# A change to a kernel

A Trainium2 kernel in raw Bass. Each change is traced through the code before it is run; then its result is given, and at the end why.

## The inputs

From the reference program:

~~~python
D_MODEL = 2048
BATCH = 1
SEQ = 256
DEPTH = 2
N_EVEN = (DEPTH + 1) // 2
N_ODD = DEPTH // 2
RMS_EPS = 1e-6
HG_HEADS = 8
HG_KDIM = 128
HG_VDIM = D_MODEL // 2 // HG_HEADS
HG_CHUNK = 64
HG_K_TOTAL = HG_HEADS * HG_KDIM
HG_V_TOTAL = HG_HEADS * HG_VDIM
SB_HEADS = 8
SB_HEAD_DIM = D_MODEL // 2 // SB_HEADS
SB_BLOCK = 128
SB_TOTAL = SB_HEADS * SB_HEAD_DIM
AB_SIZES = (HG_K_TOTAL, HG_K_TOTAL, HG_V_TOTAL, HG_V_TOTAL, SB_TOTAL, SB_TOTAL, SB_TOTAL)
AB_IN_DIM = sum(AB_SIZES)
AB_SPLITS = tuple(int(v) for v in np.cumsum(AB_SIZES)[:-1])
MIX_WIDTH = HG_V_TOTAL + SB_TOTAL
POOL_WINDOWS = (2, 4, 8, 16)
N_POOL_GROUPS = len(POOL_WINDOWS)
POOL_GROUP = D_MODEL // N_POOL_GROUPS
FFN_HIDDEN = -(-8 * D_MODEL // (3 * 256)) * 256
kernel_name = 'hgrn2_stickbreak_pool_hybrid'
_drawn_inputs = setup_inputs
def setup_inputs(seed: int = 0) -> dict:
    key = jax.random.key(seed)
    ks = jax.random.split(key, 14)
    f32 = jnp.float32
    nrm = lambda k, shape, fan_in: jax.random.normal(k, shape, f32) * (fan_in ** -0.5)
    return {
        'x': jax.random.normal(ks[0], (BATCH, SEQ, D_MODEL), f32),
        'mix_norm': 1.0 + 0.02 * jax.random.normal(ks[1], (DEPTH, D_MODEL), f32),
        'ffn_norm': 1.0 + 0.02 * jax.random.normal(ks[2], (DEPTH, D_MODEL), f32),
        'final_norm': 1.0 + 0.02 * jax.random.normal(ks[3], (D_MODEL,), f32),
        'ab_w_in': nrm(ks[4], (N_EVEN, D_MODEL, AB_IN_DIM), D_MODEL),
        'lb_logits': 0.1 * jax.random.normal(ks[5], (N_EVEN + 1, HG_K_TOTAL), f32),
        'hg_out_norm': 1.0 + 0.02 * jax.random.normal(ks[6], (N_EVEN, HG_VDIM), f32),
        'ab_w_out': nrm(ks[7], (N_EVEN, MIX_WIDTH, D_MODEL), MIX_WIDTH),
        'pool_w': nrm(ks[8], (N_ODD, N_POOL_GROUPS, POOL_GROUP, POOL_GROUP), POOL_GROUP),
        'pool_scale': 1.0 + 0.02 * jax.random.normal(ks[9], (N_ODD, D_MODEL), f32),
        'ffn_w_gate': nrm(ks[10], (DEPTH, D_MODEL, FFN_HIDDEN), D_MODEL),
        'ffn_w_up': nrm(ks[11], (DEPTH, D_MODEL, FFN_HIDDEN), D_MODEL),
        'ffn_w_down': nrm(ks[12], (DEPTH, FFN_HIDDEN, D_MODEL), FFN_HIDDEN),
    }
def setup_inputs(seed=0):
    import zlib
    import numpy as np
    out = dict(_drawn_inputs(seed))
    spreads = {}
    factors = {'mix_norm': 2.741,
     'ffn_norm': 3.272,
     'final_norm': 2.939,
     'lb_logits': 8.0,
     'hg_out_norm': 6.301,
     'pool_scale': 4.78}
    for name, (base, spread) in spreads.items():
        noise = np.random.default_rng([zlib.crc32(name.encode()), seed]).standard_normal(out[name].shape)
        drawn = base * np.exp(spread * noise) if base else spread * noise
        out[name] = __import__('jax').numpy.asarray(drawn.astype(out[name].dtype))
    for name, factor in factors.items():
        out[name] = (out[name] * factor).astype(out[name].dtype)
    return out
~~~

## The kernel

This version passes the check below. Parts that the changes do not touch are left out, as marked.

~~~python
from contextlib import ExitStack, contextmanager
from dataclasses import dataclass
import concourse.bass as bass
from concourse import mybir
F32 = mybir.dt.float32
F32R = mybir.dt.float32r
U32 = mybir.dt.uint32
ALU = mybir.AluOpType
ACT = mybir.ActivationFunctionType
AX = mybir.AxisListType
P = 128
TOKENS = 256
# ... lines 13 to 18 left out
RING = 4
AHEAD = 3
COLS = 256
DEPTH = 8
SLOT = DEPTH * COLS
QA, FA, IA, GA, QB, KB, VB = (1024 * n for n in range(7))
UNITS = (3, 2, 2, 2, 2)
WIDE = 512
# ... lines 27 to 52 left out
V_MIX, V_FFN, V_LB, V_HGN, V_ALL = 0, 32, 64, 80, 81
# ... lines 54 to 104 left out
def places():
    free = [(s % RING, s + 1) for s in range(S_FFN0 - RING, S_FFN0)]
    laps, out, s = [S_FFN0 // RING] * RING, {}, S_FFN0
    def take():
        at, lo = free.pop(0)
        laps[at] += 1
        return Place(at, lo, laps[at])
# ... lines 112 to 123 left out
def split_at(t):
    return t % RING if t < S_FFN0 else (t - S_FFN0) % AHEAD
# ... lines 126 to 131 left out
STORES = ((0, 3 * WIDE, D), (2 * WIDE, 3 * WIDE, D))
class Count:
    def __init__(self, base, stride=0, i=0):
        self.base, self.stride, self.i = base, stride, i
    def __add__(self, k):
        return Count(self.base + k, self.stride, self.i)
    def times(self, k):
        return Count(self.base * k, self.stride * k, self.i)
    def lap(self):
        return Count(self.base // RING, self.stride // RING, self.i)
    @property
    def place(self):
        assert self.stride % RING == 0
        return self.base % RING
    @property
    def parity(self):
        assert self.stride % 2 == 0
        return self.base % 2
    @property
    def value(self):
        return self.base + self.i * self.stride if self.stride else self.base
# ... lines 153 to 180 left out
def trunk(nc, x, mix_norm, ffn_norm, final_norm, ab_w_in, lb_logits, hg_out_norm, ab_w_out,
          pool_w, pool_scale, w_gate, w_up, w_down, out):
    with ExitStack() as ctx:
# ... lines 184 to 190 left out
        hi = sb("hi", [P, RING, SLOT], F32R)
        lo = sb("lo", [P, RING, SLOT], F32R)
# ... lines 193 to 195 left out
        ident = sb("ident", [P, P])
        ones = sb("ones", [P, P])
        vecs = sb("vecs", [P, V_ALL])
        rows_in = sb("rows_in", [P, 2 * P])
        vrows = rows_in[:, 0:P]
# ... lines 201 to 214 left out
            return work[:, a:a + 512].rearrange("p (c t) -> p c t", c=2)
        q, k, vT = pair(0), pair(512), pair(1024)
        values = work[:, 1024:2048].rearrange("p (h s v) -> p h s v", h=4, s=2)
        vnat = work[:, 1536:2048].rearrange("p (h s v) -> p h s v", h=2, s=2)
        att = work[:, 2048:2816].rearrange("p (h b t) -> p h b t", h=2, b=3)
        att_sb = work[:, 2048:2816].rearrange("p (h t) -> p h t", h=2)
        att_own = work[:, 2048:2560].rearrange("p (g t) -> p g t", g=4)
        att_cross = work[:, 2560:2816].rearrange("p (h t) -> p h t", h=2)
        W2 = 386
        sg = work[:, 2816:2816 + 772]
        kp = work[:, 3588:3588 + 772]
        cum = work[:, 4360:4360 + 772]
        reset = work[:, 5132:5132 + 772]
        sg2, kp2, reset2 = (a.rearrange("p (h w) -> p h w", h=2) for a in (sg, kp, reset))
        pre, suf, gate = pair(5376), pair(3328), pair(4864)
        xl = [pair(3840), pair(4352)]
        diag = work[:, 2048:2304].rearrange("p (h t) -> p h t", h=2)
        junk = mid[:, 0:4, :, :].rearrange("p a b t -> p (a b t)")
        zt = [work[:, a:a + 1024].rearrange("p (h d) -> p h d", h=2) for a in (0, 1024)]
        g_of = work[:, 0:2048].rearrange("p (u h d) -> p u h d", u=2, h=2)
        c11 = work[:, 6864:7376]
        sig = work[:, 2048:3072].rearrange("p (h d) -> p h d", h=2)
        def sums_view(a):
            return a.rearrange("p (u d h t) -> p u d h t", u=2, d=4, h=2)
        mid_sums = mid[:, 8:16, :, :].rearrange("p k c t -> p (k c t)")
        sums = [[sums_view(mid_sums[:, 2048 * c:2048 * (c + 1)]) for c in range(2)],
                [sums_view(a[:, AHEAD, :]) for a in (hi, lo)]]
        def kept_view(a):
            return work[:, a:a + 1024].rearrange("p (d h t) -> p d h t", d=4, h=2)
        x_kept = [[[kept_view(3072), kept_view(4096)], [kept_view(5120), kept_view(6144)]],
                  [[kept_view(2048), kept_view(3072)], [kept_view(4096), kept_view(5120)]]]
        window = work[:, 5120:6656].rearrange("p (g t) -> p g t", g=GROUPS)
        across = work[:, 3072:5120]
        window_hi = hi[:, AHEAD, 0:GROUPS * 3 * P].rearrange("p (g t) -> p g t", g=GROUPS)
        window_lo = lo[:, AHEAD, 0:GROUPS * P].rearrange("p (g t) -> p g t", g=GROUPS)
        z_halves = [mid[:, 4 * n:4 * n + 4, :, :].rearrange("p k c t -> p (k c t)")
                    .rearrange("p (c h d) -> p c h d", c=2, h=2) for n in range(2)]
# ... lines 252 to 258 stand in the diff
        bank_x, bank_q5, bank_q3, bank_q4 = (aux[:, n, :] for n in range(4))
        bank_q6, bank_p7 = main[:, 0, :], main[:, 1, :]
        x_loaded, raw_loaded = semaphores("x_loaded", 4), semaphores("raw_loaded", RING)
        out_scaled = semaphores("out_scaled", 5)
        last_half = sem("last_half")
        last_added = sem("last_added")
        ident_made = sem("ident_made")
        ones_made = sem("ones_made")
        pads_made = sem("pads_made")
        hi_ready = sem("hi_ready")
        cross_ready = sem("cross_ready")
        row_sq = sem("row_sq")
        row_rms = sem("row_rms")
        vec_T = sem("vec_T")
        vecs_ready = sem("vecs_ready")
        lb_diff = sem("lb_diff")
        lb_ready = sem("lb_ready")
        h_hi = sem("h_hi")
        wt_ready = sem("wt_ready")
        sb_hi = sem("sb_hi")
        sb_sig = sem("sb_sig")
        f_sig = sem("f_sig")
        q_sig = sem("q_sig")
        g_sig = sem("g_sig")
        cross_att = sem("cross_att")
        hg_sq = sem("hg_sq")
        hg_rms = sem("hg_rms")
        hg_hi = sem("hg_hi")
        lo_ready = sem("lo_ready")
        job_emptied = sem("job_emptied")
        row_rstd = sem("row_rstd")
        diag_ready = sem("diag_ready")
        rstd_bc = sem("rstd_bc")
        z_scale_made = sem("z_scale_made")
        divided = sem("divided")
        h_ready = sem("h_ready")
        sb_out = sem("sb_out")
        w_ready = sem("w_ready")
# ... lines 297 to 308 left out
        slot_used = sem("slot_used")
# ... lines 310 to 320 left out
        vec_loaded = sem("vec_loaded")
# ... lines 322 to 342 left out
        hi_first = sem("hi_first")
# ... lines 344 to 347 left out
        def _(sp):
            x_rows = x[0].rearrange("(h p) d -> p h d", p=P)
            def load_x(c):
                sp.dma_start(xn[:, :, WIDE * c:WIDE * (c + 1)], x_rows[:, :, WIDE * c:WIDE * (c + 1)]
                             ).then_inc(x_loaded[c], 16)
            def load(s, src, depth):
                need(sp, lo_ready, s + (1 - RING))
# ... lines 355 to 359 left out
            def wide_rows(w, row, col, depth=4):
                return w[row:row + depth * P, col:col + WIDE].rearrange("(k p) c -> p k c", p=P)
            def first_half(a):
                return raw[:, 0, 1024 * a:1024 * (a + 1)].rearrange("p (k c) -> p k c", k=2)
            sp.dma_start(vrows[V_MIX:V_MIX + 32, :], mix_norm.rearrange("l (t p) -> (l t) p", p=P)
# ... lines 365 to 369 left out
            load(Count(1), wide_rows(ab_w_in[0], WIDE, VB), 4)
            for k in (2, 3):
                load_x(k)
                load(Count(k), wide_rows(ab_w_in[0], WIDE * k, VB), 4)
            for v in range(2):
                if v == 1:
                    for k in range(4):
                        load(Count(S_V[v] + k), wide_rows(ab_w_in[0], WIDE * k, VB + WIDE * v), 4)
# ... lines 378 to 387 left out
            for s0, row in ((S_OUTB, 1024), (S_OUTA, 0)):
                for m in range(4):
                    for i in range(2):
                        load(Count(s0 + 2 * m + i), wide_rows(ab_w_out[0], row + WIDE * i, WIDE * m), 4)
            def place(p, src):
                sp.wait_ge(lo_ready, p.free)
                sp.dma_start(raw[:, p.at, :].rearrange("p (k c) -> p k c", k=4), src).then_inc(raw_loaded[p.at], 16)
            def gate_block(layer, g, k):
                for p, (row, u) in zip(PLACES[g.blocks[k]], ((0, 0), (0, 1), (1, 1), (1, 0))):
                    place(p, wide_rows(w_gate[layer], WIDE * (2 * k + row), WIDE * (g.a + u)))
            def unit(w, s, u):
                for k in range(4):
                    place(PLACES[s + k][0], wide_rows(w, WIDE * k, WIDE * u))
            for layer, groups in enumerate(LAYERS):
# ... lines 402 to 404 left out
                for g in groups:
# ... lines 406 to 411 left out
                    for k in range(2):
                        place(PLACES[g.x + k][0], wide_rows(w_gate[layer], WIDE * (2 * k + 1), WIDE * g.a))
                    unit(w_up[layer], g.ups[1], g.a + 1)
                    for m, (s, _) in enumerate(g.early):
                        place(PLACES[s][0], wide_rows(w_down[layer], WIDE * (g.a - 1), WIDE * m))
                    for s, m, i in g.down:
                        place(PLACES[s][0], wide_rows(w_down[layer], WIDE * (g.a + i), WIDE * m))
                        if g.final and m == 0 and i == 1:
                            sp.wait_ge(slot_used, g.x + 2)
# ... lines 421 to 431 left out
        def _(pool):
            chain = Chain(pool, pool_chain)
            nc.gpsimd.memset(ones[:], 1.0).then_inc(ones_made, 1)
            chain.link(nc.gpsimd.memset(ident[:], 0.0))
# ... lines 436 to 439 left out
            nc.gpsimd.affine_select(out=ident[:], in_=ident[:], compare_op=ALU.not_equal, fill=1.0, base=0,
# ... lines 441 to 463 left out
            pool.wait_ge(slot_used, LAYERS[0][-1].x + 2)
# ... lines 465 to 470 left out
            tiles = ((0, 2 * P), (2 * P, P))
            chain.settle()
            for g in range(GROUPS):
                for at, width in tiles:
# ... lines 475 to 478 left out
            for g, w in enumerate(WINDOWS):
                for at, width in tiles:
                    m = window[:, g, at:at + width]
                    chain.link(nc.gpsimd.affine_select(out=m, in_=m, compare_op=ALU.is_ge, fill=0.0, base=w - 1,
                                                       pattern=[[-1, width]], channel_multiplier=1))
            chain.settle()
            for g in range(GROUPS):
                for at, width in tiles:
                    m = window[:, g, at:at + P]
                    nc.gpsimd.tensor_tensor(m, m, ident[:], ALU.subtract).then_inc(windows_made, 1)
        @block.scalar
        def _(sc):
            def copy(out_, in_):
                return nc.scalar.copy(out_, in_)
            def split(s):
                need(sc, raw_loaded[s.place], (s.lap() + 1).times(16))
                need(sc, slot_used, s + (1 - RING))
                copy(hi[:, s.place, :], raw[:, s.place, :]).then_inc(hi_ready, 1)
            def prepare(t):
                if t in BLOCK_OF:
                    s0, i = BLOCK_OF[t]
                    p = PLACES[s0][SOURCE[i]]
                    if i in SUM_FOR:
                        sc.wait_ge(sum_made, BLOCK_SUMS * block_index(s0) + SUM_FOR[i])
                    else:
                        sc.wait_ge(raw_loaded[p.at], 16 * p.lap)
                else:
                    p = PLACES[t][0]
                    sc.wait_ge(raw_loaded[p.at], 16 * p.lap)
                sc.wait_ge(slot_used, split_free(t))
                copy(hi[:, split_at(t), :], raw[:, p.at, :]).then_inc(hi_ready, 1)
            def take_cross(s, job):
                need(sc, slot_used, s + 1)
                need(sc, job_emptied, job)
                copy(cross, bank(job)[:, :, TOKENS:]).then_inc(cross_ready, 1)
            def sigmoid(out_, in_, scale=1.0):
                return nc.scalar.activation(out_, in_, ACT.Sigmoid, scale=scale)
            def root(out_, in_, scale):
                return nc.scalar.activation(out_, in_, ACT.Sqrt, bias=eps[:, 0:1], scale=scale)
            for src, at, n in ((ffn_norm.rearrange("l (t p) -> (l t) p", p=P), V_FFN, 32),
                               (lb_logits.rearrange("l (t p) -> (l t) p", p=P), V_LB, 16),
# ... lines 520 to 541 stand in the diff
            split(Count(3))
            split(Count(4))
            for h in range(2):
                if h == 0:
                    for c in range(4):
                        sc.wait_ge(x_loaded[c], 16)
                else:
                    sc.wait_ge(row_sq, 1)
                nc.scalar.activation(junk, xn[:, h, :], ACT.Square, accum_out=rows[:, h:h + 1]).then_inc(row_sq, 1)
                split(Count(5 + h))
            sc.wait_ge(ident_made, 1)
            sc.wait_ge(row_sq, 2)
            root(rows, rows, 1.0 / D).then_inc(row_rms, 1)
            sc.wait_ge(lb_diff, 1)
            sigmoid(lbs[:, 0, :], lbs[:, 1, :]).then_inc(lb_ready, 1)
            def sb_after(s):
                for p in range(PAIRS):
                    done = S_QK[p] + 4
                    if s == done:
                        if p == 0:
                            sc.wait_ge(pads_made, 1)
                            sc.wait_ge(z_scale_made, 2)
                        sc.wait_ge(z_done, p + 1)
                        sigmoid(sg2[:, :, 0:P], aux[:, 1:3, 0:P], z_scale[:, 0, 0:1])
                        sigmoid(sg2[:, :, P + 1:W2 - 1], aux[:, 1:3, P:3 * P], z_scale[:, 0, 1:2])
                        sigmoid(kp2[:, :, 0:P], aux[:, 1:3, 0:P], z_scale[:, 1, 0:1])
                        sigmoid(kp2[:, :, P + 1:W2 - 1], aux[:, 1:3, P:3 * P], z_scale[:, 1, 1:2]).then_inc(sb_sig, 1)
                    if s == done + 2:
                        sc.wait_ge(w_T, p + 1)
                        copy(att_sb, aux[:, 1:3, 0:3 * P]).then_inc(wt_ready, 1)
                    if s == done + 3:
                        sc.wait_ge(sb_pv, p + 1)
                        copy(mid[:, 8 + 2 * p:10 + 2 * p, 0, :], aux[:, 3, :].rearrange("p (h t) -> p h t", h=2)
                             ).then_inc(sb_hi, 1)
            for v in range(2):
                for c in range(4):
                    if v == 1 or c == 3:
                        split(Count(S_V[v] + c + RING))
# ... lines 580 to 601 left out
            def hg_last(p, j):
                if j == 0:
                    need(sc, level_done, p.times(LEVELS + 1) + (LEVELS + 1))
                    copy(att_cross, aux[:, 2, 0:2 * P].rearrange("p (h t) -> p h t", h=2)).then_inc(cross_att, 1)
# ... lines 606 to 612 left out
                if j == 3:
                    need(sc, hg_o, p + 1)
                    copy(mid[:, tiles_of(p), 0, :], xl[0]).then_inc(hg_hi, 1)
# ... lines 616 to 622 left out
            def take_hi(k, dst, gain, o=None):
                sc.wait_ge(turned, k + 1)
                if gain is None:
                    o = aux[:, 2:4, :] if o is None else o
                    copy(dst, o.rearrange("p b (d t) -> p (b d) t", t=TOKENS)).then_inc(turn_hi, 1)
                    return
                for d in range(4):
                    ins = nc.scalar.mul(dst[:, d, :], aux[:, 2 + d // 2, (d % 2) * TOKENS:(d % 2 + 1) * TOKENS],
                                        vecs[:, gain + d:gain + d + 1])
# ... lines 632 to 636 left out
            def square(norm, m):
                for h in range(2):
                    need(sc, sq_done, 8 * (norm - 1) + 2 * m + h)
                    nc.scalar.activation(squares, xn[:, h, WIDE * m:WIDE * (m + 1)], ACT.Square,
# ... lines 641 to 644 left out
            def keep_x(k, m, gain, layer):
                sc.wait_ge(turned, k + 1)
                kept = x_kept[layer][m // 2][m % 2]
                for d in range(4):
                    ins = nc.scalar.mul(kept[:, d].rearrange("p h t -> p (h t)"),
                                        aux[:, 2 + d // 2, (d % 2) * TOKENS:(d % 2 + 1) * TOKENS],
                                        vecs[:, gain + 4 * m + d:gain + 4 * m + d + 1])
                ins.then_inc(x_copied, 1)
                sc.wait_ge(x_copied, 4 * layer + m + 1)
                copy(act[:, 4 * m:4 * m + 4, 0, :], kept.rearrange("p d h t -> p d (h t)")).then_inc(turn_hi, 1)
            def sums_hi(layer, k):
                sc.wait_ge(a_sums, 2 * layer + k + 1)
                for u in range(2):
                    ins = copy(sums[k][0][:, u].rearrange("p d h t -> p (d h t)"),
# ... lines 659 to 663 left out
            for j in range(8):
# ... lines 665 to 671 left out
                elif j > 0:
                    keep_x(T_OUT + j // 2 - 1, j // 2 - 1, V_FFN, 0)
# ... lines 674 to 676 left out
            def unit_out(s, bank_, norm, used):
                sc.wait_ge(slot_used, s + 1)
                for h in range(2):
                    squash(sig[:, h, :], bank_[:, h, :], norm, h, used)
            def keep_up(s, g, norm):
                sc.wait_ge(slot_used, s + 1)
# ... lines 683 to 686 left out
            def start_of_layer(layer, b):
                if layer == 0:
                    if b == 0:
                        row_root(N_FFN0)
                        keep_x(T_OUT + 3, 3, V_FFN, 0)
                else:
                    if b == 0:
                        keep_x(T_MIX + 2, 2, V_FFN + DT, 1)
                        sc.wait_ge(x_mixed, GROUPS)
                        square(N_FFN1, GROUPS - 1)
                    if b == 1:
                        keep_x(T_MIX + 3, 3, V_FFN + DT, 1)
# ... lines 699 to 703 left out
            for layer, groups in enumerate(LAYERS):
                norm = (N_FFN0, N_FFN1)[layer]
                if layer == 1:
                    for g in range(GROUPS):
# ... lines 708 to 711 left out
                        copy(z_halves[g % 2][:, 0], zt[g % 2]).then_inc(z_hi, 1)
                        if g == 0:
                            take_x(T_POOL + 3, 3, V_MIX + DT)
                        else:
                            if g > 1:
                                keep_x(T_MIX + g - 2, g - 2, V_FFN + DT, 1)
# ... lines 718 to 731 left out
                for g in groups:
                    if g.first:
                        for b in range(8):
                            s = g.slot + b
                            if b == 3:
                                sc.wait_ge(row_rstd, 2 * layer + 2)
                                sc.wait_ge(a_ready, 2 * layer + 1)
                                unit_out(s, bank_a, norm, 3 * g.pair)
# ... lines 740 to 750 left out
                    for i in range(BLOCK):
                        s = g.blocks[1] + i
                        if i == 0:
                            sc.wait_ge(slot_used, s + 1)
                            copy(c11, bank_x).then_inc(p1_kept, 1)
# ... lines 756 to 765 left out
                    for n, (s, m, i) in enumerate(g.down):
# ... lines 767 to 772 left out
                        if g.final and layer == 0 and n == 6:
                            sc.wait_ge(windows_made, 2 * GROUPS)
                            copy(window_hi, window).then_inc(window_split, 1)
# ... lines 776 to 778 left out
            for h in range(2):
                sc.wait_ge(last_added, h + 1)
                sc.wait_ge(sq_done, 8 * (N_FINAL - 1) + 6 + h)
                nc.scalar.activation(squares, xn[:, h, 3 * WIDE:], ACT.Square,
# ... lines 783 to 787 left out
            nc.scalar.mul(xn[:, 1, 0:2 * WIDE], xn[:, 1, 0:2 * WIDE],
                          norms[:, N_FINAL, 1:2]).then_inc(out_scaled[4], 1)
            sc.wait_ge(out_scaled[4], 1)
            sc.dma_start(out[0, P:2 * P, 0:2 * WIDE], xn[:, 1, 0:2 * WIDE]).then_inc(out_stored, 16)
        @block.vector
        def _(ve):
# ... lines 794 to 796 left out
                return V.tensor_tensor(out_, a, b, ALU.mult)
            def split(s):
                need(ve, hi_ready, s + 1)
                V.tensor_tensor(lo[:, s.place, :], raw[:, s.place, :], hi[:, s.place, :].bitcast(F32),
                                ALU.subtract).then_inc(lo_ready, 1)
            def prepare(t):
                ve.wait_ge(hi_ready, t + 1)
                s0, i = BLOCK_OF.get(t, (t, 0))
                at = [p.at for p in PLACES[s0]]
                src = raw[:, at[SOURCE[i]], :]
                V.tensor_tensor(lo[:, split_at(t), :], src, hi[:, split_at(t), :].bitcast(F32), ALU.subtract
                                ).then_inc(lo_ready, 1)
                if t not in BLOCK_OF:
                    return
                def add(a, b):
                    V.tensor_tensor(raw[:, at[a], :], raw[:, at[a], :], raw[:, at[b], :], ALU.add
                                    ).then_inc(sum_made, 1)
                def loaded(n):
                    ve.wait_ge(raw_loaded[at[n]], 16 * PLACES[s0][n].lap)
                if i == 0:
                    loaded(1)
                    add(0, 1)
                    loaded(2)
                    add(1, 2)
                if i == 1:
                    add(0, 2)
                if i == 2:
                    loaded(3)
                    ve.wait_ge(sum_made, BLOCK_SUMS * block_index(s0) + 3)
                    add(3, 0)
            def empty(out_, s, job, crosses):
                need(ve, cross_ready, crosses + 1)
                V.tensor_tensor(out_, bank(job)[:, :, 0:TOKENS], cross, ALU.add).then_inc(job_emptied, 1)
            def divide(a, job):
                need(ve, job_emptied, job + 1)
                mul(a, a, rstd2).then_inc(divided, 1)
            def add_residual(s, bank_, m):
# ... lines 834 to 854 stand in the diff
            h_lo(3)
            split(Count(3))
            split(Count(4))
            split(Count(5))
            ve.wait_ge(vecs_ready, 2)
            V.tensor_tensor(lbs[:, 1, :], vecs[:, V_LB:V_LB + HEADS], vecs[:, V_LB + HEADS:V_LB + 2 * HEADS],
                            ALU.subtract).then_inc(lb_diff, 1)
            ve.wait_ge(row_rms, 1)
            V.reciprocal(rows, rows).then_inc(row_rstd, 1)
            ve.wait_ge(row_rstd, 1)
            for h in range(2):
                V.tensor_scalar(diag[:, h, :], ident[:], rows[:, h:h + 1], None, ALU.mult).then_inc(diag_ready, 1)
            for n, sign in enumerate((1.0, -1.0)):
                V.tensor_scalar(z_scale[:, n, :], rows, sign * float(P) ** -0.5, None, ALU.mult
                                ).then_inc(z_scale_made, 1)
            def sb_after(s):
                for p in range(PAIRS):
                    done = S_QK[p] + 4
                    if s == done:
                        ve.wait_ge(sb_sig, p + 1)
                        for at in (0, P + 1 + P):
                            a, b = kp2[:, :, at:at + P], sg2[:, :, at:at + P]
                            chain.link(V.tensor_tensor(a, a, tri[:, 1:2, :].to_broadcast((P, 2, P)), ALU.max))
                            chain.link(V.tensor_tensor(b, b, tri[:, 0:1, :].to_broadcast((P, 2, P)), ALU.mult))
                        chain.settle()
                        chain.link(V.tensor_tensor_scan(cum[:, ::-1], kp[:, ::-1], reset[:, ::-1], 0.0,
                                                        ALU.mult, ALU.add))
                        chain.settle()
                        mul(sg[:, 0:2 * W2 - 1], sg[:, 0:2 * W2 - 1], cum[:, 1:2 * W2]).then_inc(w_ready, 1)
                    if s == done + 3:
                        ve.wait_ge(sb_hi, p + 1)
                        V.tensor_tensor(mid[:, 8 + 2 * p:10 + 2 * p, 1, :],
                                        aux[:, 3, :].rearrange("p (h t) -> p h t", h=2),
                                        mid[:, 8 + 2 * p:10 + 2 * p, 0, :].bitcast(F32), ALU.subtract).then_inc(sb_out, 1)
            def keep_values(dst, s, job, width):
                need(ve, slot_used, s + 1)
                for n in range(2):
                    ins = V.tensor_scalar(dst[:, :, n, :],
                                          bank(job)[:, n, 0:width].rearrange("p (h v) -> p h v", v=P),
# ... lines 894 to 897 left out
            for v in range(2):
                for c in range(4):
# ... lines 900 to 902 left out
                    if c == 3:
                        need(ve, sb_pv, 2 * v)
                        keep_values(values, Count(s), Count(J_V[v]), WIDE)
# ... lines 906 to 949 left out
            def hg_own(p, j):
# ... lines 951 to 975 left out
                elif j == 5:
                    need(ve, diag_done, p + 1)
                    chain.link(mul(att_own, aux[:, 3, :].rearrange("p (g t) -> p g t", g=4),
                                   ident[:].unsqueeze(1).to_broadcast((P, 4, P))))
# ... lines 980 to 1008 left out
            def hg_last(p, j):
                if j == 0:
                    keep_level(LEVELS - 1)
                if j == 2:
# ... lines 1013 to 1018 left out
                    for c in range(2):
                        ins = V.scalar_tensor_tensor(xl[0][:, c, :], xl[0][:, c, :], vecs[:, V_HGN:V_HGN + 1],
# ... lines 1021 to 1038 left out
            def take_lo(k, dst, gain, o=None):
                ve.wait_ge(turn_hi, k + 1)
                if gain is None:
                    o = aux[:, 2:4, :] if o is None else o
# ... lines 1043 to 1045 left out
                for d in range(4):
                    ins = V.scalar_tensor_tensor(dst[:, d, 1, :],
                                                 aux[:, 2 + d // 2, (d % 2) * TOKENS:(d % 2 + 1) * TOKENS],
                                                 vecs[:, gain + d:gain + d + 1], dst[:, d, 0, :].bitcast(F32),
# ... lines 1050 to 1091 left out
            def gate_out(layer, u, slot_of, norm, k):
                ve.wait_ge(turned, k)
                for h in range(2):
                    ve.wait_ge(gate_sig, 2 * (UNIT_ALL * layer + u) + h + 1)
                    ins = scaled(g_of[:, slot_of, h, :], bank_a[:, h, :], norm, h, sig[:, h, :])
# ... lines 1097 to 1099 left out
            def up_out(s, slot_of, norm):
                need(ve, slot_used, s + 1)
# ... lines 1102 to 1107 left out
            def keep_z(g):
                s = Count(S_POOL + g)
                need(ve, slot_used, s + 1)
                need(ve, mix_done, g - 1)
                for h in range(2):
                    ins = V.scalar_tensor_tensor(zt[g % 2][:, h, :], (bank_a, bank_b)[g % 2][:, h, :],
                                                 norms[:, N_MIX1, h:h + 1], across[:, WIDE * g:WIDE * (g + 1)],
# ... lines 1115 to 1122 left out
            def mix_in(g):
                ve.wait_ge(mix_done, g + 1)
                xs = xn[:, :, WIDE * g:WIDE * (g + 1)]
                V.tensor_tensor(xs, xs, aux[:, 0:2, :], ALU.add).then_inc(x_mixed, 1)
            for j in range(8):
# ... lines 1128 to 1130 left out
                if j % 2:
                    add_residual(Count(S_OUTB + j), bank(Count(J_OUTB + j // 2)), j // 2)
# ... lines 1133 to 1135 left out
            for j in range(8):
                if j % 2:
                    add_residual(Count(S_OUTA + j), bank(Count(J_OUTA + j // 2)), j // 2)
# ... lines 1139 to 1166 left out
            for layer, groups in enumerate(LAYERS):
# ... lines 1168 to 1186 left out
                def combine(g, b):
                    c21, e = sig[:, 1, :], g_of[:, 1, 1, :]
                    u0 = 2 * (UNIT_ALL * layer + g.a)
                    if b == 0:
                        ve.wait_ge(slot_used, g.x + 2)
# ... lines 1192 to 1213 left out
                for g in groups:
# ... lines 1215 to 1236 left out
                    ve.wait_ge(slot_used, g.x + 1)
# ... lines 1238 to 1251 left out
                    for m, (s, _) in enumerate(g.early):
                        add_residual(Count(s), (bank_a, bank_b)[m % 2], m)
                        prepare(s + AHEAD)
                    for n, (s, m, i) in enumerate(g.down):
                        if i == 1 and s + 1 < SLOTS:
                            add_residual(Count(s), (bank_a, bank_b)[m % 2], m)
# ... lines 1258 to 1267 left out
                        if g.final and layer == 1 and n in AFTER:
# ... lines 1269 to 1271 left out
                            for h in range(2):
                                xs = xn[:, h, WIDE * (m - 1):WIDE * m]
                                ins = mul(xs, xs, across[:, WIDE * (m - 1):WIDE * m])
# ... lines 1275 to 1278 left out
            for h in range(2):
                row = norms[:, N_FINAL, h:h + 1]
                xs = xn[:, h, 3 * WIDE:]
# ... lines 1282 to 1292 left out
                V.scalar_tensor_tensor(xs, xs, row, across[:, 3 * WIDE:],
                                       ALU.mult, ALU.mult).then_inc(out_scaled[2 * h + 1], 1)
        @block.tensor
        def _(pe):
            mm = nc.tensor.matmul
            def slot(s, job, rhs, k0, depth, first, last):
                if first:
                    need(pe, job_emptied, job + (-1))
                need(pe, lo_ready, s + 1)
                for c in range(2):
                    for n in range(depth):
                        at = n * COLS + c * P
                        mm(bank(job)[:, c, :], hi[:, s.place, at:at + P], rhs[:, k0 + n, :, :],
                           start=(first and n == 0), stop=False)
                        ins = mm(bank(job)[:, c, TOKENS:], lo[:, s.place, at:at + P], rhs[:, k0 + n, 0, :],
                                 start=False, stop=(last and n == depth - 1))
                ins.then_inc(slot_used, 1)
            def turn(out_, in_):
                return nc.tensor.transpose(out_, in_, ident[:])
            def turn_x(c):
                pe.wait_ge(x_loaded[c], 16)
                for d in range(4):
                    for h in range(2):
                        ins = turn(start_bank(2 * c + d // 2)[:, d % 2, h * P:(h + 1) * P],
                                   xn[:, h, (4 * c + d) * P:(4 * c + d + 1) * P])
                ins.then_inc(x_T, 1)
            def weigh(o, v0, v1, a00, a01, a11):
                mm(o[:, 0:P], v0, a00, start=True, stop=False)
                mm(o[:, P:2 * P], v0, a01, start=False, stop=False)
                return mm(o[:, P:2 * P], v1, a11, start=False, stop=True)
            def sb_after(s):
                for p in range(PAIRS):
                    done = S_QK[p] + 4
                    if s == done:
                        pe.wait_ge(divided, p + 1)
                        for h in range(2):
                            mm(aux[:, 1 + h, 0:P], q[:, h, 0:P], k[:, h, 0:P], start=True, stop=True)
                            ins = mm(aux[:, 1 + h, P:3 * P], q[:, h, P:], k[:, h, :], start=True, stop=True)
# ... lines 1331 to 1338 left out
                        pe.wait_ge(wt_ready, p + 1)
                        pe.wait_ge(job_emptied, J_V[p // 2] + 1)
                        need(pe, sb_out, p)
                        for h in range(2):
                            v0, v1 = (values[:, 2 * (p % 2) + h, n, :] for n in range(2))
                            ins = weigh(aux[:, 3, h * TOKENS:(h + 1) * TOKENS], v0, v1,
                                        *(att[:, h, n, :] for n in range(3)))
                        ins.then_inc(sb_pv, 1)
            def wide(s, o2, lhs, k0, first, last):
                pe.wait_ge(hi_ready, s + 1)
                at = split_at(s)
                for c in range(2):
                    for h in range(2):
                        for n in range(4):
                            w_hi = hi[:, at, n * WIDE:(n + 1) * WIDE]
                            mm(o2[:, h, :], lhs[:, k0 + n, c, h * P:(h + 1) * P], w_hi,
                               start=(first and c == 0 and n == 0), stop=False)
                pe.wait_ge(lo_ready, s + 1)
                for h in range(2):
                    for n in range(4):
                        w_lo = lo[:, at, n * WIDE:(n + 1) * WIDE]
                        ins = mm(o2[:, h, :], lhs[:, k0 + n, 0, h * P:(h + 1) * P], w_lo, start=False,
                                 stop=(last and n == 3))
                ins.then_inc(slot_used, 1)
            def wide_job(s, job, lhs, k0, first, last):
                if first:
                    need(pe, job_emptied, job - 1)
                wide(s, bank(Count(job)), lhs, k0, first, last)
            def product(s, o, a, first, last):
                pe.wait_ge(hi_ready, s + 1)
                at = split_at(s)
                for c in range(2):
                    for n in range(4):
                        mm(o, a[c][:, n, :], hi[:, at, n * WIDE:(n + 1) * WIDE],
                           start=(first and c == 0 and n == 0), stop=False)
                pe.wait_ge(lo_ready, s + 1)
                for n in range(4):
# ... lines 1376 to 1391 stand in the diff
                    need(pe, job_emptied, job + (-1))
                need(pe, lo_ready, s + 1)
                for n in range(DEPTH):
                    w_hi, w_lo = (a[:, s.place, n * COLS:(n + 1) * COLS] for a in (hi, lo))
                    for h in range(2):
                        o = bank(job)[:, h, 0:COLS]
                        t_hi, t_lo = (act[:, k0 + n, c, h * P:(h + 1) * P] for c in range(2))
                        mm(o, t_hi, w_hi, start=(first and n == 0), stop=False)
                        mm(o, t_hi, w_lo, start=False, stop=False)
                        ins = mm(o, t_lo, w_hi, start=False, stop=(last and n == DEPTH - 1))
                ins.then_inc(slot_used, 1)
            pe.wait_ge(ones_made, 1)
            for n in range(12):
# ... lines 1405 to 1433 stand in the diff
                    for j in range(4):
                        slot(Count(S_QK[p] + j), Count(J_QK[p] + j // 2), act, DEPTH * (j % 2), DEPTH,
                             j % 2 == 0, j % 2 == 1)
                        if p == 0 and j == 0:
                            pe.wait_ge(diag_ready, 2)
                            mm(aux[:, 3, 0:TOKENS], ones[:], diag.rearrange("p h t -> p (h t)"), start=True, stop=True
                               ).then_inc(rstd_bc, 1)
                        sb_after(S_QK[p] + j)
            def level(p, lv):
                need(pe, x_level, p.times(LEVELS + 1) + (lv + 1))
                need(pe, level_kept, p.times(LEVELS) + (lv - 1 if lv else 0))
                if lv == 1:
                    need(pe, cross_att, p)
                X = xl[lv % 2]
                for h in range(2):
                    if lv == LEVELS:
                        ins = mm(aux[:, 2, h * P:(h + 1) * P], X[:, h, 0:P], X[:, h, P:], start=True, stop=True)
                        continue
                    for n in range(2):
                        tile = X[:, h, n * P:(n + 1) * P]
                        upper = tile.rearrange("p (n two j) -> p n two j", two=2, j=1 << lv)[:, :, 1, :]
                        ins = mm(aux[:, 1 + lv % 2, (2 * h + n) * 64:(2 * h + n + 1) * 64], tile, upper,
                                 start=True, stop=True)
                ins.then_inc(level_done, 1)
            def hg_own(p, j):
                s, job = p.times(HG_SLOTS) + (S_HG + j), p.times(HG_JOBS) + (J_HG + j // 2)
                if j in (4, 5):
                    natural(s, job, DEPTH * (j % 2), j % 2 == 0, j % 2 == 1)
                else:
                    slot(s, job, act, DEPTH * (j % 2), DEPTH, j % 2 == 0, j % 2 == 1)
                if j == 5:
                    need(pe, q_ready, p + 1)
                    need(pe, hg_rms, p)
                    if p.stride == 0:
                        pe.wait_ge(sb_out, PAIRS)
                    for h in range(2):
                        for n in range(2):
                            ins = mm(aux[:, 3, (2 * h + n) * P:(2 * h + n + 1) * P], k[:, h, n * P:(n + 1) * P],
# ... lines 1472 to 1481 left out
            def hg_last(p, j):
# ... lines 1483 to 1494 left out
                if j == 2:
                    need(pe, hg_sq, p + 1)
                    mm(aux[:, 3, :], ones[:], xl[0].rearrange("p h t -> p (h t)"), start=True, stop=True
# ... lines 1498 to 1506 left out
            def turn_wide(k, src, o=None):
                need(pe, turn_taken, k)
                for d in range(4):
                    for h in range(2):
                        at = (d % 2) * TOKENS + h * P
                        ins = turn((aux[:, 2:4, :] if o is None else o)[:, d // 2, at:at + P],
# ... lines 1513 to 1516 left out
            def turn_xn(k, m):
                turn_wide(k, xn[:, :, WIDE * m:WIDE * (m + 1)])
            def mix(g):
# ... lines 1520 to 1524 left out
                mm(aux[:, 0, :], window_hi[:, g, 0:P], Z[:, 0, 0, :], start=True, stop=False)
                mm(aux[:, 0, :], window_hi[:, g, 0:P], Z[:, 1, 0, :], start=False, stop=False)
                mm(aux[:, 0, :], window_lo[:, g, :], Z[:, 0, 0, :], start=False, stop=True)
                for c in range(2):
                    mm(aux[:, 1, :], window_hi[:, g, 2 * P:], Z[:, c, 1, :], start=(c == 0), stop=False)
                    ins = mm(aux[:, 1, :], window_hi[:, g, P:2 * P], Z[:, c, 0, :], start=False, stop=(c == 1))
# ... lines 1531 to 1566 left out
            for layer, groups in enumerate(LAYERS):
                if layer == 1:
                    for g in range(GROUPS):
                        pe.wait_ge(turn_taken, T_POOL + g + 1)
                        pe.wait_ge(job_emptied, J_POOL + g - 1)
                        wide(S_POOL + g, (bank_a, bank_b)[g % 2], act, 4 * g, True, True)
# ... lines 1573 to 1580 left out
                for g in groups:
                    if g.first:
                        for b in range(8):
# ... lines 1584 to 1587 left out
                            wide(g.slot + b, (bank_a, bank_b)[b // 4], act, 4 * (b % 4), b % 4 == 0, b % 4 == 3)
# ... lines 1589 to 1614 left out
                    for m, (s, job) in enumerate(g.early):
# ... lines 1616 to 1619 left out
                        wide(s, (bank_a, bank_b)[m % 2], mid, 0, True, True)
                    for n, (s, m, i) in enumerate(g.down):
# ... lines 1622 to 1626 left out
                        wide(s, (bank_a, bank_b)[m % 2], mid, 4 * g.homes[i], i == 0, i == 1)
# ... lines 1628 to 1635 left out
            for h in range(2):
                for s, m, i in final.down[-2:]:
                    at = split_at(s)
                    pe.wait_ge(hi_ready, s + 1)
                    pe.wait_ge(lo_ready, s + 1)
                    for n in range(4):
                        w_hi, w_lo = (a[:, at, n * WIDE:(n + 1) * WIDE] for a in (hi, lo))
                        t_hi, t_lo = (mid[:, 4 * i + n, c, h * P:(h + 1) * P] for c in range(2))
                        mm(bank_b[:, h, :], t_hi, w_hi, start=(i == 0 and n == 0), stop=False)
                        mm(bank_b[:, h, :], t_lo, w_hi, start=False, stop=False)
                        ins = mm(bank_b[:, h, :], t_hi, w_lo, start=False, stop=(i == 1 and n == 3))
# ... lines 1647 to 1662 left out
~~~

## The check

Each version is built for the chip and then run in the instruction-level simulator with its race detector on. The run must end, and the outputs must be finite and agree with the reference within bounds. A version can fail by a data race, a semaphore race, a deadlock, NaN or inf, wrong values, a read of memory that it has not written, or a refusal by the build. The simulator fills memory that was never written with NaN and refuses most reads of bytes that still belong to an earlier tile.

## Change 1, to the kernel above

~~~diff
--- before.py
+++ after.py
@@ -252,7 +252,8 @@
         main = ctx.enter_context(nc.psum_tensor("main", [P, 4, 512], F32))
         aux = ctx.enter_context(nc.psum_tensor("aux", [P, 4, 512], F32))
         def start_bank(n):
-            return (main if n < 4 else aux)[:, n % 4, :].rearrange("p (c t) -> p c t", c=2)
+            tensor, at = ((aux, 0), (aux, 1), (aux, 2), (aux, 3), (main, 2), (main, 3), (aux, 0), (aux, 1))[n]
+            return tensor[:, at, :].rearrange("p (c t) -> p c t", c=2)
         def bank(job):
             return main[:, 2 * job.parity:2 * job.parity + 2, :]
         bank_a, bank_b = main[:, 0:2, :], main[:, 2:4, :]
@@ -520,22 +521,23 @@
                                (hg_out_norm, V_HGN, 1)):
                 sc.dma_start(vrows[at:at + n, :], src).then_inc(vec_loaded, 16)
             sc.wait_ge(vec_T, 1)
-            copy(vecs[:, 0:V_FFN], aux[:, 2, 0:V_FFN]).then_inc(vecs_ready, 1)
+            copy(vecs[:, 0:V_FFN], main[:, 2, 0:V_FFN]).then_inc(vecs_ready, 1)
             sc.wait_ge(vecs_ready, 1)
-            def h_hi_of(c):
+            def h_hi_of(c, tiles=range(4)):
                 sc.wait_ge(x_T, c + 1)
-                for d in range(4):
+                for d in tiles:
                     nc.scalar.mul(act[:, 4 * c + d, 0, :], start_bank(2 * c + d // 2)[:, d % 2, :],
                                   vecs[:, V_MIX + 4 * c + d:V_MIX + 4 * c + d + 1]).then_inc(h_hi, 1)
-            h_hi_of(0)
+            h_hi_of(0, (0, 1))
             sc.wait_ge(raw_first, 16)
             copy(hi[:, 0, 0:1024], raw[:, 0, 0:1024]).then_inc(hi_first, 1)
-            h_hi_of(1)
+            h_hi_of(0, (2, 3))
             sc.wait_ge(raw_loaded[0], 16)
             copy(hi[:, 0, 1024:], raw[:, 0, 1024:]).then_inc(hi_ready, 1)
+            h_hi_of(1)
             split(Count(1))
             sc.wait_ge(vec_T, 2)
-            copy(vecs[:, V_FFN:], aux[:, 3, V_FFN:V_ALL]).then_inc(vecs_ready, 1)
+            copy(vecs[:, V_FFN:], main[:, 3, V_FFN:V_ALL]).then_inc(vecs_ready, 1)
             h_hi_of(2)
             split(Count(2))
             h_hi_of(3)
@@ -834,21 +836,22 @@
                 need(ve, slot_used, s + 1)
                 xs = xn[:, :, WIDE * m:WIDE * (m + 1)]
                 V.tensor_tensor(xs, xs, bank_, ALU.add).then_inc(job_emptied, 1)
-            def h_lo(c):
-                for d in range(4):
-                    ve.wait_ge(h_hi, 4 * c + 2 * (d // 2) + 2)
+            def h_lo(c, tiles=range(4)):
+                for d in tiles:
+                    ve.wait_ge(h_hi, 4 * c + d + 1)
                     V.scalar_tensor_tensor(act[:, 4 * c + d, 1, :], start_bank(2 * c + d // 2)[:, d % 2, :],
                                            vecs[:, V_MIX + 4 * c + d:V_MIX + 4 * c + d + 1],
                                            act[:, 4 * c + d, 0, :].bitcast(F32), ALU.mult, ALU.subtract
                                            ).then_inc(h_ready, 1)
-            h_lo(0)
+            h_lo(0, (0, 1))
             ve.wait_ge(hi_first, 1)
             V.tensor_tensor(lo[:, 0, 0:1024], raw[:, 0, 0:1024], hi[:, 0, 0:1024].bitcast(F32),
                             ALU.subtract).then_inc(lo_first, 1)
-            h_lo(1)
+            h_lo(0, (2, 3))
             ve.wait_ge(hi_ready, 1)
             V.tensor_tensor(lo[:, 0, 1024:], raw[:, 0, 1024:], hi[:, 0, 1024:].bitcast(F32),
                             ALU.subtract).then_inc(lo_ready, 1)
+            h_lo(1)
             split(Count(1))
             h_lo(2)
             split(Count(2))
@@ -1376,16 +1379,11 @@
                     ins = mm(o, a[0][:, n, :], lo[:, at, n * WIDE:(n + 1) * WIDE], start=False,
                              stop=(last and n == 3))
                 ins.then_inc(slot_used, 1)
-            def wide_tiles(s, job, lhs, k0, tiles):
-                at = split_at(s)
+            def first_part(tiles, w, c):
                 for n in tiles:
-                    w_hi, w_lo = (a[:, at, n * WIDE:(n + 1) * WIDE] for a in (hi, lo))
                     for h in range(2):
-                        o = bank(Count(job))[:, h, :]
-                        t_hi, t_lo = (lhs[:, k0 + n, c, h * P:(h + 1) * P] for c in range(2))
-                        mm(o, t_hi, w_hi, start=(n == 0), stop=False)
-                        mm(o, t_hi, w_lo, start=False, stop=False)
-                        ins = mm(o, t_lo, w_hi, start=False, stop=False)
+                        ins = mm(bank_a[:, h, :], act[:, n, c, h * P:(h + 1) * P], w[:, 0, n * WIDE:(n + 1) * WIDE],
+                                 start=(n == 0 and c == 0 and w is hi), stop=False)
                 return ins
             def natural(s, job, k0, first, last):
                 if first:
@@ -1405,29 +1403,37 @@
                 mm(aux[:, 1, 0:P], ones[:], ones[:], start=True, stop=True)
             pe.wait_ge(ident_made, 1)
             pe.wait_ge(mix_loaded, 16)
-            nc.tensor.transpose(aux[:, 2, 0:V_FFN], vrows[0:V_FFN, :], ident[0:V_FFN, 0:V_FFN]).then_inc(vec_T, 1)
+            nc.tensor.transpose(main[:, 2, 0:V_FFN], vrows[0:V_FFN, :], ident[0:V_FFN, 0:V_FFN]).then_inc(vec_T, 1)
             turn_x(0)
-            turn_x(1)
-            pe.wait_ge(vec_loaded, 3 * 16)
-            nc.tensor.transpose(aux[:, 3, 0:V_ALL], vrows[0:V_ALL, :], ident[0:V_ALL, 0:V_ALL]).then_inc(vec_T, 1)
             for v in range(2):
                 for c in range(4):
                     s = S_V[v] + c
                     if s == 0:
+                        pe.wait_ge(hi_first, 1)
+                        pe.wait_ge(h_hi, 2)
+                        first_part((0, 1), hi, 0)
+                        pe.wait_ge(h_ready, 2)
+                        first_part((0, 1), hi, 1)
+                        turn_x(1)
+                        pe.wait_ge(vec_loaded, 3 * 16)
+                        nc.tensor.transpose(main[:, 3, 0:V_ALL], vrows[0:V_ALL, :], ident[0:V_ALL, 0:V_ALL]
+                                            ).then_inc(vec_T, 1)
                         pe.wait_ge(lo_first, 1)
-                        pe.wait_ge(h_ready, 2)
-                        wide_tiles(0, 0, act, 0, (0, 1))
-                        pe.wait_ge(vecs_ready, 1)
+                        first_part((0, 1), lo, 0)
+                        pe.wait_ge(hi_ready, 1)
+                        pe.wait_ge(h_hi, 4)
+                        first_part((2, 3), hi, 0)
+                        pe.wait_ge(h_ready, 4)
+                        first_part((2, 3), hi, 1)
+                        pe.wait_ge(lo_ready, 1)
+                        first_part((2, 3), lo, 0).then_inc(slot_used, 1)
+                        pe.wait_ge(vecs_ready, 2)
                         turn_x(2)
-                        pe.wait_ge(h_ready, 4)
-                        pe.wait_ge(lo_ready, 1)
-                        wide_tiles(0, 0, act, 0, (2, 3)).then_inc(slot_used, 1)
                     else:
                         if v == 0:
                             pe.wait_ge(h_ready, 4 * (c + 1))
                         wide_job(s, J_V[v], act, 4 * c, c == 0, c == 3)
-                    if s == 0:
-                        pe.wait_ge(vecs_ready, 2)
+                    if s == 1:
                         turn_x(3)
                     sb_after(s)
                 for p in (2 * v, 2 * v + 1):
~~~

### Trace

1. Hunks in order.
   - `start_bank`: chunk c uses banks 2c and 2c+1 of the list. Chunk 0 has aux 0,1; chunk 1 has aux 2,3; chunk 2 has main 2,3; chunk 3 has aux 0,1.
   - Scalar: the vector copies read main 2 and main 3. `h_hi_of(0)` is cut into tiles (0,1) and (2,3) around the `hi_first` copy, and `h_hi_of(1)` moves behind the `hi_ready` copy.
   - Vector: `h_lo` takes tiles. Its wait goes from `4 * c + 2 * (d // 2) + 2` to `4 * c + d + 1`. The order of pieces follows Scalar's.
   - Tensor: `wide_tiles` becomes `first_part` on `bank_a` (main 0,1).
   - Tensor: both vector transposes move to main 2 and 3. `turn_x(1)` to `turn_x(3)` move, and new waits on `hi_first`, `h_hi`, `hi_ready` appear.

2. Is the first product complete? The old code issued hi·hi, hi·w_lo and lo·w_hi for each tile. The new calls are `(0,1), hi, 0`, `(0,1), hi, 1`, `(0,1), lo, 0`, then the same three for (2,3), so the set is equal. `start=(n == 0 and c == 0 and w is hi)` is true once per h, and h selects main 0 or main 1, so each bank is cleared once. The transposes in between go to aux 2,3 and main 3, which are other banks, so their flags cannot clear this group's bits. Later slots 1 to 3 pass `c == 0` as false and add.

3. Are the operands ready?
   - Tiles 0,1 of w_hi are columns 0:1024, written before `hi_first`. `act[:, 0:2, 0]` is covered by `h_hi` 2, and `act[:, 0:2, 1]` by `h_ready` 2.
   - `lo[:, 0, 0:1024]` is covered by `lo_first`.
   - Tiles 2,3 wait `hi_ready` 1, `h_hi` 4, `h_ready` 4 and `lo_ready` 1.
   - Every read has its wait.
   - Only the final matmul carries `slot_used`. The Trainium skill's TensorE page states that matmuls complete in program order, so that one increment is enough.

4. Could the new order deadlock?
   - Tensor runs the vector transpose and `turn_x(0)` (x_T 1), then needs `hi_first` and `h_hi` 2. Scalar supplies both from x_T 1 and the raw DMA.
   - `h_ready` 2 comes from Vector after `h_hi` 2. `turn_x(1)` gives x_T 2.
   - `lo_first`, `hi_ready` 1, `h_hi` 4, `h_ready` 4 and `lo_ready` 1 all precede any wait on x_T 2 in the Scalar and Vector streams.
   - `vecs_ready` 2 needs Scalar to pass `h_hi_of(1)` (x_T 2), `split(Count(1))` (slot 1's load, with `slot_used` at least -2) and `vec_T` 2. All of these are issued earlier.
   - `turn_x(2)` then releases `h_hi_of(2)`. Slot 1 waits `h_ready` 8 and lo/hi 2, and both are reachable. `turn_x(3)` follows, before the wait for `h_ready` 16 at slot 3. No cycle.

5. Do moved banks overwrite live data?
   - Main 2 holds the first transpose, read before `vecs_ready` 1. Main 3 holds the second, read before `vecs_ready` 2. `turn_x(2)` writes both after `vecs_ready` 2.
   - `turn_x(3)` writes aux 0,1 after slot 1's wait for `h_ready` 8, so chunk 0's Scalar and Vector reads are over.
   - The warmup matmuls in aux 1 precede `turn_x(0)` on the same queue.
   - Later users of main 2,3 and aux 1 to 3 come after slot 3's `h_ready` 16.
   - The moved writes are ordered.

6. Does Tensor write a bank while another engine reads it? While `turn_x(1)` fills aux 2,3, Scalar and Vector read only aux 0,1. While `first_part` fills main 0,1, nobody reads there. The second vector transpose touches main 3 only, and Scalar's earlier copy read main 2. These are clean.

7. What about Scalar against Vector? Tiles d=0 and d=1 of chunk 0 are `start_bank(0)[:, 0, :]` and `[:, 1, :]`. Both lie in aux 0, as columns 0:256 and 256:512 of one 2 KiB bank on all 128 partitions. Scalar issues the two `nc.scalar.mul` back to back, each with `.then_inc(h_hi, 1)`.
   - Before, Vector's d=0 read waited for `h_hi` 2, by which time Scalar had finished with the whole bank.
   - Now d=0 waits for `h_hi` 1. That value arrives when Scalar's d=0 finishes and its d=1 read of the same bank begins. Nothing orders Vector's read of aux 0 columns 0:256 against Scalar's read of aux 0 columns 256:512.

8. Does the count hold elsewhere?
   - d=2 of chunk 0 waits `h_hi` 3 while Scalar goes on to d=3 in aux 1.
   - Chunk 1, d=0 waits 5 while Scalar reads d=1 of aux 2. Chunk 2 does the same in main 2.
   - Chunk 3, d=2 waits 15 while Scalar may be reading d=3 in aux 1.
   - In all, eight bank visits are exposed. The overlap is usual where Vector keeps up, because Scalar's second 256-column read follows its first directly.

9. Is read against read harmless? The bytes are disjoint and neither access writes PSUM, so plain memory reasoning finds no hazard. The Trainium skill's PSUM page says otherwise: two different engines on the same bank and quadrant collide, a Scalar read with a Vector read included, even at disjoint columns, and colliding readers mostly get wrong data. The old wait rounded up to the pair in one bank, which no data dependence required, so it fits exactly this rule. Whether the race detector counts a pair of reads is not settled by the printed code.

10. Remaining places. `h_lo` for d=1 waits `h_hi` 2, when Scalar has left that bank. Operands keep their dtypes and shapes, and no space grows. `h_hi` has one incrementing engine, so the new Tensor waits on it are unambiguous.

11. Weighing. Arithmetic, order, deadlock and bank reuse all close. The one fault is the loosened wait `4 * c + d + 1`, which leaves Scalar and Vector reading one PSUM bank together, first in aux 0 at chunk 0. The forecast is a PSUM bank conflict. The doubt is whether the detector reports two reads. If it does not, the version should pass.

Verdict before the run: it fails with a data race (chance of passing: 37 in 100).

### Result

The version failed with a data race.

~~~text
PsumBankConflict: PSUM bank conflict (core 0): DVE READ(aux) and the earlier Activation READ(aux) both use PSUM bank 4, partitions 0-31, and nothing orders them: the earlier instruction is Activation instruction #6 and engine DVE is only synchronized with Activation instructions through #5.
Prior Instruction I-902 : ACT Activation out=[dt.float32r@act_set+512:[[8192, 128], [1, 256]]] in=[dt.float32@aux_set+256:[[2048, 128], [1, 256]], 0, dt.float32@vecs_set+1:[[81, 128], [1, 1]], 0] func=ActivationFunctionType.Identity  update:S[h_hi]++1
Current Instruction I-2681 : DVE TensorScalarPtr wait:S[h_hi]>=1 out=[dt.float32r@act_set+256:[[8192, 128], [1, 256]]] in=[dt.float32@aux_set:[[2048, 128], [1, 256]], dt.float32@vecs_set:[[81, 128], [1, 1]], dt.float32@act_set:[[8192, 128], [1, 256]]] op0=AluOpType.mult reverse0=False op1=AluOpType.subtract reverse1=False apply_transpose=False is_tensor_scalar_addr=False is_scalar_tensor_tensor=True is_tensor_tensor_scan=False negate_second_output=False  update:S[h_ready]++1
~~~

## Trying a fix

Step 7 found this fault. The message's DVE read waits for h_hi 1, the end of Activation #5, while Activation #6 (I-902, d=1) reads aux+256 in bank 4. The repair must make h_lo wait for both Scalar reads of the bank, 4 * c + 2 * (d // 2) + 2, at all eight visits of step 8.

~~~diff
--- before.py
+++ after.py
@@ -839,5 +839,5 @@
             def h_lo(c, tiles=range(4)):
                 for d in tiles:
-                    ve.wait_ge(h_hi, 4 * c + d + 1)
+                    ve.wait_ge(h_hi, 4 * c + 2 * (d // 2) + 2)
                     V.scalar_tensor_tensor(act[:, 4 * c + d, 1, :], start_bank(2 * c + d // 2)[:, d % 2, :],
                                            vecs[:, V_MIX + 4 * c + d:V_MIX + 4 * c + d + 1],
~~~

With the pair wait, Vector enters a bank only after Scalar's second read of it. The pieces (0, 1) and (2, 3) each end on a whole bank, so counts 2 and 4 come before the copies that follow, and no cycle arises. The remaining risk is a second conflict in the moved banks, such as main 2 and 3 or aux 0 and 1, that the first message hid; the traced orders make it unlikely. Chance of passing: 86 in 100.

The patched version passed the check.

The run confirms that the pair wait removes the reported conflict and that no second fault was hidden in the moved banks; the patched version was not run on a chip. The patch cures the fault. It gives up the overlap of Vector's first read of a bank with Scalar's second, which the bank rule forbids, and keeps the rest of the change. The one line serves every chunk, so no other printed place needs mending.

## Why change 1 failed

The deciding rule is in the Trainium skill's PSUM page, and the message agrees: two engines on one bank and quadrant collide, reads against reads and disjoint columns included. Before the change, the count rounded up to the pair of tiles kept Scalar and Vector apart. By that page a chip would be harmed when the reads overlap, with error 1004 and mostly wrong data for the readers. Not run on a chip.

The trace in hindsight. The forecast was right. Step 7 decided it: it set the wait value for d=0 against Scalar's next read and found the exact pair that the message prints. Step 8's values 3, 5 and 15 and its eight exposed bank visits recount correctly; the failing run shows only the first visit. The result settles the doubt in steps 9 and 11: the detector does report two reads of one bank. The patched version, which differs only in this wait, confirms under the check the closings of steps 2 to 6. Step 5's remark on later users of the banks rests partly on job numbers in left-out lines.

To carry over. When a semaphore wait between any two of Tensor, Scalar and Vector is tightened to the exact data dependence, check which PSUM bank and quadrants each operand lies in. If an instruction of the producer that the new count leaves unordered reads or writes the same bank and quadrant, at whatever columns, the old, larger count may have been what kept the two engines apart.
